# A change to a kernel

A Trainium2 kernel in raw Bass. Each change is traced through the code before it is run; then its result is given, and at the end why.

## The inputs

From the reference program:

~~~python
D_MODEL = 1024
BATCH = 1
SEQ = 512
DEPTH = 2
HEAD_DIM = 64
A_HEADS = 6
A_PAIRS = ((128, 1), (512, 4), (2048, 16))
B_HEADS = 4
B_QK_DIM = 32
B_V_DIM = 2 * B_QK_DIM
C_HEADS = 6
C_Q_LORA = 256
C_KV_LORA = 128
C_NOPE = 64
C_ROPE = 32
C_V = 64
ROPE_THETA = 10000.0
MIX_WIDTH = (A_HEADS + B_HEADS + C_HEADS) * HEAD_DIM
A_COLS = 3 * A_HEADS * HEAD_DIM
B_COLS = B_HEADS * (2 * 2 * B_QK_DIM + B_V_DIM)
C_COLS = C_Q_LORA + C_KV_LORA + C_ROPE
IN_COLS = A_COLS + B_COLS + C_COLS
NUM_BUCKETS = 32
MAX_DISTANCE = 2048
BIAS_HEADS = A_HEADS + B_HEADS
FF_DIM = -(-8 * D_MODEL // (3 * 256)) * 256
Q_BLOCK = 128
DEEPNORM_ALPHA = (2 * DEPTH) ** 0.25
DEEPNORM_BETA = (8 * DEPTH) ** -0.25
LN_EPS = 1e-5
LATENT_EPS = 1e-6
SUBLN_EPS = 1e-5
DEPTH_2 = 1
GRID_W = 64
CTX_LEN = 256
RET_HEADS = 4
RET_QK_DIM = 256
RET_V_DIM = 512
RET_CHUNK = 128
CONV_DIM = D_MODEL
CONV_WIDTH = 31
D_FF = 2816
ROPE_BASE = 10000.0
EPS = 1e-6
N_MOD = 9
RET_QK_W = RET_HEADS * RET_QK_DIM
def setup_inputs(seed=0):
    out = dict(first_inputs(seed))
    for name, value in second_inputs(seed + 1).items():
        if name != "x":
            out[name + "_2"] = value
    return out
def setup_inputs(seed=0):
    import zlib
    import numpy as np
    out = dict(_drawn_inputs(seed))
    spreads = {}
    factors = {'q_norm_g': 6.09, 'kv_norm_g': 3.589}
    for name, (base, spread) in spreads.items():
        noise = np.random.default_rng([zlib.crc32(name.encode()), seed]).standard_normal(out[name].shape)
        drawn = base * np.exp(spread * noise) if base else spread * noise
        out[name] = __import__('jax').numpy.asarray(drawn.astype(out[name].dtype))
    for name, factor in factors.items():
        out[name] = (out[name] * factor).astype(out[name].dtype)
    return out
~~~

## The kernel

This version passes the check below. Parts that the changes do not touch are left out, as marked.

~~~python
import math
from contextlib import ExitStack
import numpy as np
import concourse.bass as bass
from concourse import mybir
F32 = mybir.dt.float32
F32R = mybir.dt.float32r
ALU = mybir.AluOpType
ACT = mybir.ActivationFunctionType
ADD, SUB, MUL, MAX, MIN = ALU.add, ALU.subtract, ALU.mult, ALU.max, ALU.min
D = 1024
S = 512
SC = 256
DEPTH = 2
FF = 2816
ALPHA = (2 * DEPTH) ** 0.25
HIDDEN = [range(0, 6), range(6, 12), range(12, 17), range(17, 22)]
# ... lines 18 to 24 stand in the diff
VOFF = {}
NVEC = 0
for _name, _n in VECS:
    VOFF[_name] = NVEC
    NVEC += _n
def cols(first, n):
    return [range(first + 128 * i, first + 128 * i + 128) for i in range(n)]
def weight_plan():
# ... lines 33 to 49 stand in the diff
        t = cols(0, 6)
        for i in range(3):
            panel(("qkA", i), "w_in", l, range(8), t[2 * i:2 * i + 2])
# ... lines 53 to 69 left out
        vn = []
        for h in range(0, 6, 2):
            vn.append(list(range(128 * h + 64, 128 * h + 128)) + list(range(128 * h + 192, 128 * h + 256)))
# ... lines 73 to 81 stand in the diff
        for i in range(2):
            panel(("v", h, i), "w_in_2", 0, range(4 * i, 4 * i + 4), cols(2048 + 512 * h, 4))
        panel(("cv", 2 * h), "w_in_2", 0, range(8), [cols(6144 + 256 * h, 1)[0], cols(7168 + 256 * h, 1)[0]])
# ... lines 85 to 91 left out
    for f in range(0, 8, 2):
        panel(("gb", f), "w_in_2", 0, range(8), cols(9216 + 128 * f, 2))
    for f in range(0, 8, 2):
# ... lines 95 to 101 stand in the diff
        assert p["blocks"] <= 16
        p["at"] = at
        at += p["blocks"] * 128 * 128
    return plan, at
def lay_weights(inputs):
    plan, size = weight_plan()
    out = np.zeros(size, np.float32)
    for p in plan:
        srcs = p["src"] if isinstance(p["src"], tuple) else (p["src"],) * len(p["tiles"])
        view = out[p["at"]:p["at"] + p["blocks"] * 16384].reshape(128, len(p["ks"]), len(p["tiles"]), 128)
        k0, nk = p["ks"][0], len(p["ks"])
        for t, (src, cs) in enumerate(zip(srcs, p["tiles"])):
            w = inputs[src][p["layer"]][128 * k0:128 * (k0 + nk)]
            pad = sum(c < 0 for c in cs)
            if isinstance(cs, range):
                part = w[:, cs[0]:cs[-1] + 1]
            else:
                part = w[:, np.asarray(cs[pad:])]
# ... lines 120 to 158 left out
class Lane:
    def __init__(self, sem):
        self.sem, self.n, self.ops, self.seen = sem, 0, [], {}
    def wait(self, tokens):
        for t in tokens:
            if t is None or t == ():
                continue
            if isinstance(t, list):
                self.wait(t)
            elif self.seen.get(id(t[0]), 0) < t[1]:
                self.seen[id(t[0])] = t[1]
                self.ops.append(("wait", t[0], t[1]))
    def run(self, op, w, signal=True):
        self.wait(w)
# ... lines 173 to 176 left out
        self.ops.append(("op", op, self.sem, 1))
        return (self.sem, self.n)
    def last(self):
        return (self.sem, self.n)
    def replay(self, eng):
        for o in self.ops:
            if o[0] == "wait":
# ... lines 184 to 188 left out
class Slot:
    def __init__(self, ap):
        self.ap, self.tokens, self.taken = ap, [], False
    @property
    def free(self):
        return self.tokens
    @free.setter
    def free(self, tokens):
        self.tokens, self.taken = tokens, False
class Ring:
    def __init__(self, slots):
        self.slots, self.i = [x if isinstance(x, Slot) else Slot(x) for x in slots], 0
    def next(self):
        for _ in self.slots:
            s = self.slots[self.i % len(self.slots)]
            self.i += 1
            if not s.taken:
                break
        assert not s.taken
        s.taken = True
        return s
def build(nc, a, out, stop=None):
    plan, _ = weight_plan()
# ... lines 212 to 214 left out
    with ctx:
        def sb(name, shape, kb, dt=F32):
            return nc.alloc_sbuf_tensor_at(name, shape, dt, offset=base + int(kb * KB))
        def sem(name):
            return ctx.enter_context(nc.semaphore(name))
        PE, AC, VE, GP, SP = (Lane(sem("s_" + n)) for n in ("pe", "act", "dve", "pool", "sp"))
        banks = [ctx.enter_context(nc.psum_tensor(f"ps{i}", [128, 512], F32)) for i in range(8)]
        PB = Ring([b[:, :] for b in banks[:4]])
        OB = Ring([b[:, :] for b in banks[4:]])
        AB = Ring(PB.slots + OB.slots[:2])
        ZB = Ring(OB.slots[2:])
        def act(o, i, func, w, scale=1.0, bias=0.0, accum=None):
            if accum is None:
                return AC.run(lambda e: e.activation(o, i, func, bias=bias, scale=scale), w)
            return AC.run(lambda e: e.activation(o, i, func, bias=bias, scale=scale, accum_out=accum), w)
        def copy(L, o, i, w):
            if L is AC:
                return act(o, i, ACT.Copy, w)
            return L.run(lambda e: e.tensor_copy(o, i), w)
        def tt(o, x, y, op, w, L=VE):
            return L.run(lambda e: e.tensor_tensor(o, x, y, op), w)
        def ts(o, x, s1, op0, w, s2=None, op1=None, L=VE):
            if op1 is None:
                return L.run(lambda e: e.tensor_scalar(o, x, s1, None, op0), w)
            return L.run(lambda e: e.tensor_scalar(o, x, s1, s2, op0, op1), w)
        def stt(o, x, s, y, op0, op1, w):
            return VE.run(lambda e: e.scalar_tensor_tensor(out=o, in0=x, scalar=s, in1=y, op0=op0, op1=op1), w)
        def recip(o, i, w):
            return VE.run(lambda e: e.reciprocal(o, i), w)
        def mm(o, l, r, start, stop, w=(), signal=False):
            return PE.run(lambda e: e.matmul(o, l, r, start=start, stop=stop), w, signal)
        def mm3(o, l, r, start, stop, w=(), signal=False):
            mm(o, l[0], r[0], start, False, w)
            mm(o, l[0], r[1], False, False)
            return mm(o, l[1], r[0], False, stop, signal=signal)
        def dma(L, o, i, w, s, n):
            L.wait(w)
            L.ops.append(("op", lambda e: e.dma_start(o, i), s, 16))
            return (s, 16 * n)
        def raw(ap):
            return ap.bitcast(F32)
        def split(o, i, w):
            t = copy(AC, o[0], i, w)
            return tt(o[1], i, raw(o[0]), SUB, [t, w])
# ... lines 259 to 264 left out
        X = sb("X", [128, 8, 512], 48)
        A1 = (sb("A1h", [128, 8, 512], 64, F32R), sb("A1l", [128, 8, 512], 80, F32R))
        mats = sb("mats", [128, 512], 96)
        ident, flip, ones, half = (mats[:, 128 * i:128 * i + 128] for i in range(4))
        vec = sb("vec", [128, NVEC], 98)
        small = sb("small", [128, 416], 100)
        R = 101.75
        def v(name, i=0, n=1):
            return vec[:, VOFF[name] + i:VOFF[name] + i + n]
        sm_at = [0]
        def sm(n=1):
            sm_at[0] += n
            assert sm_at[0] <= 416
            return small[:, sm_at[0] - n:sm_at[0]]
        s_ld = [sem(f"s_ld{i}") for i in range(12)]
        s_w = [sem(f"s_w{i}") for i in range(2)]
# ... lines 281 to 285 left out
        stream = [p for p in plan if not p["raw"]]
        mods = [p for p in plan if p["raw"]]
        made = []
        def w_panel(q, buf, slot, s, n):
            w = q["blocks"] * 128
            src = bass.AP(wd.tensor, q["at"], [[w, 128], [1, w]])
            p = Panel()
            p.load = dma(SP, buf[:, 0:w], src, slot.free, s, n)
            p.n, p.nt, p.key, p.raw, p.buf = w, len(q["tiles"]), q["key"], q["raw"], buf
            return p
# ... lines 296 to 310 left out
        at = [0]
        def w_take(key):
            i = at[0]
            at[0] += 1
            assert stream[i]["key"] == key, (stream[i]["key"], key)
            w_prep(i)
            w_prep(i + 1)
            return made[i]
        def w_block(p, k, t, n=1):
            o = (k * p.nt + t) * 128
            if p.raw:
                return p.buf[:, o:o + 128 * n]
            return whi[p.i % 2][:, o:o + 128 * n], wlo[p.i % 2][:, o:o + 128 * n]
        def w_done(p, tok):
            hl[p.i % 2].free = [tok]
            w_load(p.i + 2)
        class Op:
            def __init__(self, pair, n):
                self.pair, self.n, self.tok = pair, n, [None] * 32
                self.read = []
            def at(self, k, lo=0, hi=None):
                hi = self.n if hi is None else hi
                return self.pair[0][:, k, lo:hi], self.pair[1][:, k, lo:hi]
        def product(bank, p, t, op, k0=0, w=(), cs=None):
            nk = p.n // 128 // p.nt
            o = bank.ap[:, 0:op.n] if cs is None else bank.ap[:, cs:cs + op.n]
            tok = None
            for k in range(nk):
                tok = mm3(o, w_block(p, k, t), op.at(k0 + k), k == 0, k == nk - 1,
                          [p.ready, bank.free, op.tok[k0 + k], w] if k == 0 else [op.tok[k0 + k]], k == nk - 1)
            return tok
        def product2(p, op, tiles=(0, 1), order=None):
            order = list(range(p.n // 128 // p.nt)) if order is None else order
            bs = [PB.next() for _ in tiles]
            toks = [None, None]
            for n, k in enumerate(order):
                for i, t in enumerate(tiles):
                    b, last = bs[i], n == len(order) - 1
                    toks[i] = mm3(b.ap[:, 0:op.n], w_block(p, k, t), op.at(k), n == 0, last,
                                  [p.ready, b.free if n == 0 else None, op.tok[k]], last)
            return bs, toks
        def tokens(p, accs, op, k0, k1, cstart):
            tok = None
            for k in range(k0, k1):
                for st, b in enumerate(accs):
                    n = 128 * p.nt
# ... lines 357 to 363 stand in the diff
            return dma(GP, o, i, [], s_ld[nld[0] - 1], 1)
        w_load(0)
        s_x = [sem(f"s_x{i}") for i in range(4)]
# ... lines 367 to 370 left out
        T0 = R + 22
# ... lines 372 to 375 left out
        t_mats = ld(mats[:, :], a["mats"])
        t_vec = ld(vec[:, :], a["vec"])
# ... lines 378 to 383 left out
        eps5, eps6, warm = sm(), sm(), sm()
# ... lines 385 to 388 left out
        for l in range(DEPTH):
# ... lines 390 to 395 left out
            t_nlam.append(ts(nl, df, -LAM_INIT[l], ADD, [t]))
            nlam.append(nl)
            t_sbl.append(ts(sg, v("subln", l), 1.0 - LAM_INIT[l], MUL, [t_vec]))
# ... lines 399 to 410 stand in the diff
        hk = sb("hk", [128, 10, 512], T0 + 18)
        for i in range(2):
            b = PB.next()
# ... lines 414 to 416 left out
        s_g = sem("s_g")
# ... lines 418 to 420 left out
        t_tb = [None] * 10 + [t_caus]
# ... lines 422 to 428 left out
        TMP = None
        RS = None
        def scratch(kb, name):
            nonlocal TMP, RS
            T = sb("tmp_" + name, [128, 4, 512], kb)
            TMP = Ring([T[:, i, :] for i in range(3)])
            RS = Slot(T[:, 3, :])
            hand_over()
            for s in TMP.slots + [RS]:
                s.free = [fence]
        fence = []
        def hand_over():
# ... lines 441 to 456 stand in the diff
                for _ in range(n):
                    c, s_, tok, q = self.wait.pop(0)
                    self.t = mm(self.b.ap[:, 0:self.n], ones, s_, c == 0, c == self.nch - 1,
                                [self.b.free if c == 0 else None, tok, t_mats], True)
# ... lines 461 to 466 stand in the diff
            b = (bank or PB).next()
            t = None
            for i, s in enumerate(srcs):
# ... lines 470 to 472 left out
        def square_sum(srcs, toks, n, lhs=None, bank=None):
# ... lines 474 to 481 left out
            return b, t
        def rstd(b, t, n, count, eps):
            act(warm, eps5, ACT.Sqrt, [t_e5])
# ... lines 485 to 515 stand in the diff
                ta = stt(q.ap[:, 0:n], src[:, c, 0:n], sc(c), RS.ap[:, 0:n], MUL, MUL, [t, t_sc, q.free])
                if sh is None:
                    op.tok[c] = split(op.at(c), q.ap[:, 0:n], [ta, w])
                else:
# ... lines 520 to 613 stand in the diff
                    for op, hid, add in streams:
                        bs, tb_ = product2(p, hid)
                        for i in range(2):
# ... lines 617 to 631 left out
        VC = sb("VC", [128, 4, 384], 64)
        LQ = (sb("LQh", [128, 2, 512], T0 + 30, F32R), sb("LQl", [128, 2, 512], T0 + 34, F32R))
        LK = (sb("LKh", [128, 1, 512], T0 + 38, F32R), sb("LKl", [128, 1, 512], T0 + 40, F32R))
        KR = sb("KR", [128, 512], T0 + 42)
        PP = sb("PP", [128, 4, 512], T0 + 44)
        PT = sb("PT", [128, 2, 13, 128], T0 + 52)
        HA = sb("HA", [128, 3, 512], T0 + 65)
        LR = HA[:, 1:3, :]
        HID = (sb("HIDh", [128, 6, 512], T0, F32R), sb("HIDl", [128, 6, 512], T0 + 12, F32R))
# ... lines 641 to 646 stand in the diff
            opA1.tok[c] = split(opA1.at(c), X[:, c, :], [x_tok[c]])
        evac_flip = [0]
        def copy_out(o, i, w):
# ... lines 650 to 653 left out
        for l in range(DEPTH):
# ... lines 655 to 666 left out
            for n in range(3):
                p = w_take(("qkA", n))
                bs, tb_ = product2(p, opA1)
# ... lines 670 to 684 left out
            def scores(qk, i):
                qap, kap, toks = qk
# ... lines 687 to 869 left out
            t_qc, t_kc, t_vc = [None] * 6, [None] * 6, [None] * 4
            def kcol(h):
                return KC[h // 3][:, h % 3, :]
            def third_kind():
                p = w_take(("uq",))
                sc = 96 ** -0.5
                for h in range(6):
# ... lines 877 to 881 left out
                    tv = stt(q2.ap[64:96, :], b.ap[64:96, :], -sc, rope[64:96, 0, :], MUL, MUL, [t, ta, q2.free])
# ... lines 883 to 898 left out
                for s4 in range(4):
# ... lines 900 to 902 left out
                    t_vc[s4] = copy_out(VC[:, s4, :], b.ap[:, 0:384], [t, over])
                    b.free = [t_vc[s4]]
                    yield
# ... lines 906 to 918 stand in the diff
                for i in range(2):
                    b, t = bs[i], tb_[i]
                    xt_[f + i] = stt(X[:, f + i, :], X[:, f + i, :], ALPHA, b.ap, MUL, ADD, [t, x_tok[f + i]])
                    b.free = [xt_[f + i]]
                    total.push(f + i, xt_[f + i])
# ... lines 924 to 934 stand in the diff
                    op.tok[c] = split_plus(op.at(c), q.ap, v("ln", g0 + 8 + c), [ta, read])
                    q.free = [op.tok[c]]
# ... lines 937 to 943 stand in the diff
            sil = Ring([SIL[:, i, :] for i in range(2)])
            for s_ in sil.slots:
                s_.free = [fence]
            acc_tok = list(h_tok)
            def add_first(f, b, t, g):
                if g == 0:
                    acc_tok[f] = stt(X[:, f, :], X[:, f, :], ALPHA, b.ap, MUL, ADD, [t, acc_tok[f], opN.tok[f]])
# ... lines 951 to 983 stand in the diff
            t = tt(la, la, dec, MAX, [t])
            t = act(la, la, ACT.Exp, [t], scale=-1.0)
            t = ts(lb, la, 2.0, ADD, [t])
# ... lines 987 to 993 left out
            t = tt(lc, lc, la, MUL, [t])
            tmn = ts(ld_, dec, 0.0, MIN, [t_vec])
            t = stt(lg, lc, -2.0, ld_, MUL, ADD, [t, tmn])
# ... lines 997 to 1019 stand in the diff
                xa[f] = stt(X[:, f, :], b.ap, gain[:, f:f + 1], X[:, f, :], MUL, ADD, [t, xa[f], tg])
                return xa[f]
# ... lines 1022 to 1035 stand in the diff
            for s_ in TMP.slots + [RS]:
                s_.free = [fence, t_spill]
            O_ = sb("O_", [128, 4, 512], 48)
            DT = sb("DT", [128, 896], R)
            DC = sb("DC", [128, 640], R + 3.5)
            YR = sb("YR", [128, 8, 512], R + 24)
# ... lines 1042 to 1052 left out
            XT = sb("XT", [128, 896], R + 100.25)
            RP = sb("RP", [128, 144], R + 103.75)
            s_c2 = sem("s_c2")
# ... lines 1056 to 1066 left out
            s_cv = [sem(f"s_cv{i}") for i in range(2)]
            t_cv = [None] * 8
# ... lines 1069 to 1120 left out
            for h in range(HEADS):
# ... lines 1122 to 1219 left out
                for c in range(4):
# ... lines 1221 to 1224 left out
                    tv = tt(q.ap, q.ap, O_[:, c, :], MUL, [ta, t_o[c]])
# ... lines 1226 to 1257 left out
            SGB = sb("SGB", [128, 8, 512], R + 40)
            CV = sb("CV", [128, 8, 512], R + 56)
            YO = (sb("YOh", [128, 8, 512], R + 72, F32R), sb("YOl", [128, 8, 512], R + 88, F32R))
            scratch(R, "d")
            for s_ in TMP.slots + [RS]:
                s_.free = [fence]
            s_cr = sem("s_cr")
            t_cvr = dma(GP, CV[:, :, :], a["scv"], [t_cv, fence], s_cr, 1)
# ... lines 1266 to 1287 stand in the diff
                for i in range(2):
                    b, t = bs[i], tb_[i]
                    c = f + i
# ... lines 1291 to 1316 stand in the diff
            s_out = sem("s_out")
            t_fin = [dma(SP, out[:, c, :], X[:, c, :], [x_tok[c]], s_out, c + 1) for c in range(8)][-1]
        SP.wait([t_fin])
        block = ctx.enter_context(nc.Block())
        @block.sync
        def _(eng):
            SP.replay(eng)
        @block.gpsimd
        def _(eng):
            GP.replay(eng)
        @block.scalar
        def _(eng):
            AC.replay(eng)
        @block.tensor
        def _(eng):
            PE.replay(eng)
        @block.vector
        def _(eng):
# ... lines 1335 to 1340 left out
    def put(name, cols_, at=0):
# ... lines 1342 to 1349 left out
    for name, src, n in (("nf1", "norm_ffn1_2", 8), ("nmix", "norm_mix_2", 8), ("nf2", "norm_ffn2_2", 8),
                         ("gn", "ret_gn_w_2", 16), ("convb", "conv_b_2", 8), ("clnw", "conv_ln_w_2", 8),
                         ("clnb", "conv_ln_b_2", 8)):
# ... lines 1353 to 1365 left out
def kernel(**inputs):
# ... lines 1367 to 1373 left out
    aps["scv"] = nc.dram_tensor("scv", (128, 8, 512), F32).ap()
# ... lines 1375 to 1379 left out
~~~

## The check

Each version is built for the chip and then run in the instruction-level simulator with its race detector on. The run must end, and the outputs must be finite and agree with the reference within bounds. A version can fail by a data race, a semaphore race, a deadlock, NaN or inf, wrong values, a read of memory that it has not written, or a refusal by the build. The simulator fills memory that was never written with NaN and refuses most reads of bytes that still belong to an earlier tile.

## Change 1, to the kernel above

~~~diff
--- before.py
+++ after.py
@@ -18,7 +18,8 @@
 CONV_W = 31
 HEADS = 4
 NEG = 1e30
-FILL_A, FILL_B = 1.6, 0.9
+FILL_A, FILL_B, FILL_C = 1.6, 0.9, 1.8
+MODS_C, MODS_0 = 48, 16
 LAM_INIT = [0.8 - 0.6 * math.exp(-0.3 * l) for l in range(DEPTH)]
 VECS = [("bmod", 72), ("ln", 64), ("qg", 4), ("kvg", 2), ("subln", 2), ("nf1", 8), ("nmix", 8), ("nf2", 8),
         ("fin", 8), ("gn", 16), ("convw", 8 * CONV_W), ("convb", 8), ("clnw", 8), ("clnb", 8), ("decay", 8)]
@@ -33,17 +34,12 @@
     plan = []
     def panel(key, src, layer, ks, tiles, raw=False):
         plan.append({"key": key, "src": src, "layer": layer, "ks": list(ks), "tiles": tiles, "raw": raw})
-    mod = [0]
-    def mod_panel():
-        if mod[0] < 36:
-            panel(("mod", mod[0]), "w_mod_2", 0, range(8), cols(256 * mod[0], 2), raw=True)
-            mod[0] += 1
-    def ffn(name, gate, up, down, layer, gcol, ucol, mods):
+    for m in range(36):
+        panel(("mod", m), "w_mod_2", 0, range(8), cols(256 * m, 2), raw=True)
+    def ffn(name, gate, up, down, layer, gcol, ucol):
         for g, js in enumerate(HIDDEN):
             for j in js:
                 panel((name, "gu", j), (gate, up), layer, range(8), [cols(gcol + 128 * j, 1)[0], cols(ucol + 128 * j, 1)[0]])
-                if mods:
-                    mod_panel()
             for f in range(0, 8, 2):
                 panel((name, "down", g, f), down, layer, js, cols(128 * f, 2))
     for l in range(DEPTH):
@@ -73,9 +69,8 @@
         panel(("ukv",), "w_ukv", l, range(1), kn + vn)
         for f in range(0, 8, 2):
             panel(("wo", f), "w_o", l, range(8), cols(128 * f, 2))
-        ffn(("ffn", l), "w_gate", "w_up", "w_down", l, 0, 0, True)
-    assert mod[0] == 36
-    ffn(("ffn1",), "w_ffn1_in_2", "w_ffn1_in_2", "w_ffn1_out_2", 0, 0, FF, False)
+        ffn(("ffn", l), "w_gate", "w_up", "w_down", l, 0, 0)
+    ffn(("ffn1",), "w_ffn1_in_2", "w_ffn1_in_2", "w_ffn1_out_2", 0, 0, FF)
     for h in range(HEADS):
         panel(("q", h), "w_in_2", 0, range(8), cols(256 * h, 2))
         panel(("k", h), "w_in_2", 0, range(8), cols(1024 + 256 * h, 2))
@@ -95,7 +90,7 @@
         panel(("co", f), "w_conv_out_2", 0, range(8), cols(128 * f, 2))
     for f in range(0, 8, 2):
         panel(("wout", f), "w_out_2", 0, range(8), cols(128 * f, 2))
-    ffn(("ffn2",), "w_ffn2_in_2", "w_ffn2_in_2", "w_ffn2_out_2", 0, 0, FF, False)
+    ffn(("ffn2",), "w_ffn2_in_2", "w_ffn2_in_2", "w_ffn2_out_2", 0, 0, FF)
     at = 0
     for p in plan:
         p["blocks"] = len(p["ks"]) * len(p["tiles"])
@@ -357,7 +352,6 @@
                     tok = mm3(b.ap[:, 0:n], op.at(k, 128 * st, 128 * st + 128), w_block(p, k - k0, 0, p.nt),
                               k == 0, k == 7, [p.ready, b.free if k == 0 else None, op.tok[k]], k == k1 - 1)
             return tok
-        bg = []
         nld = [0]
         def ld(o, i):
             nld[0] += 1
@@ -399,12 +393,7 @@
             sbl.append(sg)
         csil = sm(16)
         t_csil = act(csil, cc, ACT.Silu, [t_cc])
-        cs4 = sb("cs4", [128, 8, 4], 100 + 1.625, F32R)
         csv = csil.rearrange("p (k n) -> p k n", n=2)
-        t_ = copy(VE, cs4[:, :, 0:2], csv, [t_csil])
-        t_cs4 = tt(cs4[:, :, 2:4], csv, raw(cs4[:, :, 0:2]), SUB, [t_])
-        sum4 = sm(2)
-        t_sum4 = tt(sum4[0:4, :], ident[0:4, 0:2], ident[0:4, 2:4], ADD, [t_mats])
         MOD = sm(144)
         t_mod = [None] * 36
         grow = sb("grow", [10, 640], T0 + 49)
@@ -441,16 +430,33 @@
             nonlocal fence
             fence = [PE.last(), AC.last(), VE.last(), GP.last()]
         class Stat:
-            def __init__(self, n, nch, square, src, ring=None, lag=2):
-                self.lag = lag
-                self.n, self.nch, self.square, self.src, self.wait, self.b = n, nch, square, src, [], (ring or OB).next()
+            def __init__(self, n, nch, square, src, ring=None, lag=2, acc=None):
+                self.lag, self.acc = lag, acc
+                self.n, self.nch, self.square, self.src, self.wait = n, nch, square, src, []
+                self.b = None if acc else (ring or OB).next()
+                self.ta = None
             def push(self, c, tok):
+                n = self.n
+                if self.acc:
+                    o = self.acc.ap[:, 0:n]
+                    if self.square and c == 0:
+                        self.ta = act(o, self.src(c), ACT.Square, [tok, self.acc.free])
+                    elif self.square:
+                        q = TMP.next()
+                        t = act(q.ap[:, 0:n], self.src(c), ACT.Square, [tok, q.free])
+                        self.ta = tt(o, o, q.ap[:, 0:n], ADD, [self.ta, t], L=GP)
+                        q.free = [self.ta]
+                    elif c == 0:
+                        self.ta = tok
+                    else:
+                        self.ta = tt(o, self.src(0) if c == 1 else o, self.src(c), ADD, [self.ta, tok, self.acc.free], L=GP)
+                    return
                 if len(self.wait) >= self.lag:
                     self.flush(1)
                 if self.square:
                     q = TMP.next()
-                    ta = act(q.ap[:, 0:self.n], self.src(c), ACT.Square, [tok, q.free])
-                    self.wait.append((c, q.ap[:, 0:self.n], ta, q))
+                    ta = act(q.ap[:, 0:n], self.src(c), ACT.Square, [tok, q.free])
+                    self.wait.append((c, q.ap[:, 0:n], ta, q))
                 else:
                     self.wait.append((c, self.src(c), tok, None))
             def flush(self, n):
@@ -461,6 +467,11 @@
                     if q is not None:
                         q.free = [self.t]
             def done(self):
+                if self.acc:
+                    self.b = OB.next()
+                    self.t = mm(self.b.ap[:, 0:self.n], ones, self.acc.ap[:, 0:self.n], True, True,
+                                [self.b.free, self.ta, t_mats], True)
+                    self.acc.free = [self.t]
                 self.flush(len(self.wait))
                 return self.b, self.t
         def col_sum(srcs, toks, n, lhs=None, bank=None):
@@ -485,31 +496,37 @@
             t = act(RS.ap[:, 0:n], b.ap[:, 0:n], ACT.Sqrt, [t, RS.free, t_e5, t_e6], scale=1.0 / count, bias=eps)
             b.free = [t]
             return recip(RS.ap[:, 0:n], RS.ap[:, 0:n], [t])
-        def layer_norm(src, nch, n, toks, eps, emit, total=None):
+        def layer_norm(src, nch, n, toks, eps, emit, total=None, gap=None):
             cnt = 128 * nch
             if total is None:
                 total = Stat(n, nch, False, lambda c: src[:, c, 0:n])
                 for c in range(nch):
                     total.push(c, toks[c])
             b, t = total.done()
+            if gap:
+                gap(2)
             sq = Stat(n, nch, True, lambda c: src[:, c, 0:n])
             for c in range(nch):
                 tc = stt(src[:, c, 0:n], b.ap[:, 0:n], -1.0 / cnt, src[:, c, 0:n], MUL, ADD, [t, toks[c]])
                 sq.push(c, tc)
             b.free = [tc]
             b, t = sq.done()
+            if gap:
+                gap(4)
             t = rstd(b, t, n, cnt, eps)
             last = None
             for c in range(nch):
                 last = emit(c, t)
             RS.free = [VE.last()]
             return last
-        def rms_mod(src, op, nch, n, toks, eps, sc, sh, w=(), t_sc=None, total=None):
+        def rms_mod(src, op, nch, n, toks, eps, sc, sh, w=(), t_sc=None, total=None, gap=None):
             if total is None:
                 total = Stat(n, nch, True, lambda c: src[:, c, 0:n])
                 for c in range(nch):
                     total.push(c, toks[c])
             b, t = total.done()
+            if gap:
+                gap(5)
             t = rstd(b, t, n, 128 * nch, eps)
             for c in range(nch):
                 q = TMP.next()
@@ -520,94 +537,102 @@
                     op.tok[c] = split_plus(op.at(c), q.ap[:, 0:n], sh(c), [ta, w])
                 q.free = [op.tok[c]]
             RS.free = [VE.last()]
-        mod_at, mod_made = [0], []
+        mod_made = []
         s_md = [sem(f"s_md{i}") for i in range(2)]
-        mraw, mhl = [Slot(None), Slot(None)], Slot(None)
+        mraw = [Slot(None), Slot(None)]
         MW = [sb(f"MW{i}", [128, 2048], T0 + 28 + 8 * i) for i in range(2)]
-        MH = (sb("MWh", [128, 2048], T0 + 44, F32R), sb("MWl", [128, 2048], T0 + 52, F32R))
-        def mod_load(limit):
+        mrow = Ring([sb("mrow", [2, 256], T0 + 83)[:, :]])
+        mod_limit, mod_n, mod_wait = [0], [0], []
+        def mod_load():
             m = len(mod_made)
-            if m < limit:
-                p = w_panel(mods[m], MW[m % 2], mraw[m % 2], s_md[m % 2], m // 2 + 1)
-                mod_made.append(p)
-        def mod_prep(m, limit):
-            if m < limit:
-                h = copy(AC, MH[0][:, :], MW[m % 2][:, :], [mod_made[m].load, mhl.free])
-                t = tt(MH[1][:, :], MW[m % 2][:, :], raw(MH[0][:, :]), SUB, [h, mod_made[m].load, mhl.free])
-                mod_made[m].ready = t
-                mraw[m % 2].free = [t]
-                mod_load(limit)
-        def mod_begin(limit):
-            mraw[0].free, mraw[1].free, mhl.free = [fence], [fence], [fence]
-            for r in mrow.slots:
-                r.free = [fence]
-            mod_load(limit)
-            mod_load(limit)
-            mod_prep(mod_at[0], limit)
-        def mod_step(limit):
-            m = mod_at[0]
-            if m >= limit:
-                return
-            p = mod_made[m]
-            b = PB.next()
-            t = None
-            for k in range(8):
-                for part in MH:
-                    t = mm(b.ap[0:4, 0:256], cs4[:, k, :], part[:, 256 * k:256 * k + 256],
-                           k == 0 and part is MH[0], k == 7 and part is MH[1], [p.ready, b.free, t_cs4], k == 7)
-            mhl.free = [t]
-            mod_at[0] += 1
-            r = mrow.next()
-            r.free = [copy(AC, r.ap, b.ap[0:4, 0:256], [t, r.free])]
-            b.free = r.free
-            mod_prep(m + 1, limit)
-            mod_turn()
-            mod_wait.append((m, r, r.free))
-            if mod_at[0] == limit:
-                mod_turn()
-        mrow = Ring([sb(f"mrow{i}", [4, 256], T0 + 60 + i)[:, :] for i in range(2)])
-        mod_wait = []
+            if m < mod_limit[0]:
+                mod_made.append(w_panel(mods[m], MW[m % 2], mraw[m % 2], s_md[m % 2], m // 2 + 1))
+        def mod_begin(limit, guard):
+            mod_limit[0] = limit
+            for s_ in mraw + mrow.slots:
+                s_.free = [guard]
+            mod_load()
+            mod_load()
         def mod_turn():
             if not mod_wait:
                 return
             m, r, tr = mod_wait.pop(0)
-            b = PB.next()
+            b = AB.next()
             for tl in range(2):
-                t = mm(b.ap[:, 2 * tl:2 * tl + 2], r.ap[:, 128 * tl:128 * tl + 128], sum4[0:4, :], True, True,
-                       [tr, b.free, t_sum4], tl == 1)
+                t = mm(b.ap[:, 2 * tl:2 * tl + 2], r.ap[:, 128 * tl:128 * tl + 128], ident[0:2, 0:2], True, True,
+                       [tr, b.free, t_mats], tl == 1)
             r.free = [t]
             for tl in range(2):
                 d = MOD[:, 4 * m + 2 * tl:4 * m + 2 * tl + 2]
                 t_mod[m] = ts(d, b.ap[:, 2 * tl:2 * tl + 2], v("bmod", 2 * m + tl), ADD, [t, t_vec])
             b.free = [t_mod[m]]
+        def mod_parts():
+            for m in range(36):
+                p = mod_made[m]
+                b = AB.next()
+                for k in range(8):
+                    t = mm(b.ap[0:2, 0:256], csv[:, k, :], p.buf[:, 256 * k:256 * k + 256], k == 0, k == 7,
+                           [p.load, b.free, t_csil], k == 7)
+                    if k % 2 and k < 7:
+                        yield
+                mraw[m % 2].free = [t]
+                mod_turn()
+                r = mrow.next()
+                tr = copy(VE, r.ap, b.ap[0:2, 0:256], [t, r.free])
+                b.free = [tr]
+                mod_wait.append((m, r, tr))
+                mod_n[0] = m + 1
+                mod_load()
+                yield
+        mod_gen = mod_parts()
+        def mod_fill(n=4 * 36):
+            for _ in range(n):
+                if mod_n[0] >= mod_limit[0]:
+                    break
+                next(mod_gen)
+            if mod_n[0] >= mod_limit[0]:
+                mod_turn()
+        def mod_filler(n):
+            for _ in range(n):
+                mod_fill(1)
+                yield
         def mod(i, c, who):
             k = 2 * (8 * i + c) + who
             return MOD[:, k:k + 1]
-        def ffn(name, streams, silu_tmp, limit=0, last=None):
+        def gated(p, stream, jj, silu_tmp):
+            op, hid, add = stream
+            n = op.n
+            if n == 512:
+                (bg_, bu), (t1, t2) = product2(p, op)
+                gate, up = bg_.ap, bu.ap
+            else:
+                bg_ = bu = PB.next()
+                for i in range(2):
+                    for k in range(8):
+                        t1 = mm3(bg_.ap[:, 256 * i:256 * i + n], w_block(p, k, i), op.at(k), k == 0, k == 7,
+                                 [p.ready, bg_.free, op.tok[k]], k == 7)
+                        if k % 2:
+                            yield
+                t2 = t1
+                gate, up = bg_.ap[:, 0:n], bg_.ap[:, 256:256 + n]
+            q = silu_tmp.next()
+            ta = act(q.ap[:, 0:n], gate, ACT.Silu, [t1, q.free])
+            tv = tt(q.ap[:, 0:n], q.ap[:, 0:n], up, MUL, [ta, t2])
+            bg_.free, bu.free = [tv], [tv]
+            hid.tok[jj] = split(hid.at(jj), q.ap[:, 0:n], [tv, hid.read])
+            q.free = [hid.tok[jj]]
+            yield
+        def ffn(name, streams, silu_tmp, last=None, early=(), between=None):
             for g, js in enumerate(HIDDEN):
+                if g == 2 and between:
+                    between()
                 for jj, j in enumerate(js):
-                    p = w_take((name, "gu", j))
-                    tail = None
-                    for op, hid, add in streams:
-                        n = op.n
-                        if n == 512:
-                            (bg_, bu), (t1, t2) = product2(p, op)
-                            gate, up = bg_.ap, bu.ap
-                        else:
-                            bg_ = bu = PB.next()
-                            t1 = product(bg_, p, 0, op, cs=0)
-                            t2 = product(bg_, p, 1, op, cs=256, w=[t1])
-                            t1 = t2
-                            gate, up = bg_.ap[:, 0:n], bg_.ap[:, 256:256 + n]
-                        tail = t2
-                        q = silu_tmp.next()
-                        ta = act(q.ap[:, 0:n], gate, ACT.Silu, [t1, q.free])
-                        tv = tt(q.ap[:, 0:n], q.ap[:, 0:n], up, MUL, [ta, t2])
-                        bg_.free, bu.free = [tv], [tv]
-                        hid.tok[jj] = split(hid.at(jj), q.ap[:, 0:n], [tv, hid.read])
-                        q.free = [hid.tok[jj]]
-                    w_done(p, tail)
-                    mod_step(limit)
+                    done = j < len(early)
+                    p = early[j] if done else w_take((name, "gu", j))
+                    for stream in streams[:1] if done else streams:
+                        for _ in gated(p, stream, jj, silu_tmp):
+                            pass
+                    w_done(p, PE.last())
                 for f in range(0, 8, 2):
                     p = w_take((name, "down", g, f))
                     t = None
@@ -641,6 +666,35 @@
         SIL = sb("SIL", [128, 2, 512], T0 + 24)
         scratch(T0 + 71, "a")
         nm, le, rl = sm(24), sm(24), sm(24)
+        HC = sb("HC", [128, 8, 256], R)
+        HIDC = (sb("HIDCh", [128, 6, 256], R + 8, F32R), sb("HIDCl", [128, 6, 256], R + 14, F32R))
+        HIDM = (sb("HIDMh", [128, 6, 512], R + 24, F32R), sb("HIDMl", [128, 6, 512], R + 36, F32R))
+        UC1 = (sb("UC1h", [128, 8, 256], R + 66, F32R), sb("UC1l", [128, 8, 256], R + 74, F32R))
+        SIL2 = sb("SIL2", [128, 2, 512], R + 82)
+        opC, hidm, hidc = Op(UC1, 256), Op(HIDM, 512), Op(HIDC, 256)
+        s_hc = sem("s_hc")
+        MODv = MOD.rearrange("p (i c w) -> p i c w", c=8, w=2)
+        m1, m1c, m2, m2c, m3, g1, g1c, g3 = (sm(8) for _ in range(8))
+        def t_m(i):
+            return t_mod[4 * i:4 * i + 4]
+        def scaled(o, name, i, who):
+            return stt(o, MODv[:, i, :, who], 1.0, v(name, 0, 8), ADD, MUL, [t_m(i), t_vec])
+        def halved(o, i, who):
+            return ts(o, MODv[:, i, :, who], 0.5, MUL, [t_m(i)])
+        def col(ap):
+            return lambda c: ap[:, c:c + 1]
+        def context():
+            rms_mod(HC, opC, 8, 256, [t_hc] * 8, eps6, col(m1c), lambda c: mod(0, c, 1), w=[fence], t_sc=[t1b, t_m(0)])
+        def early_context():
+            for jj in range(2):
+                early.append(w_take((("ffn1",), "gu", jj)))
+                yield from gated(early[jj], (opC, hidc, None), jj, sil)
+        def gap(n):
+            for i in range(n):
+                if i % 3 == 2:
+                    mod_fill(1)
+                else:
+                    next(fill, None)
         opA1 = Op(A1, 512)
         x_tok = list(t_x)
         for c in range(8):
@@ -906,13 +960,14 @@
                 w_done(p, t)
             attend([[(mrows(QB, h, m), mrows(KB_, h, m), [t_qb[h // 2], t_kb[h // 2]]) for m in range(2)] for h in range(4)],
                    VB, t_vb, lambda h: (6 + h, t_tb[6 + h]), sub_norm, third_kind(), FILL_B)
+            mod_begin((MODS_0, 36)[l], [PE.last(), AC.last(), VE.last(), GP.last()])
             attend([[(QC[:, h, :], kcol(h), [t_qc[h], t_kc[h]])] for h in range(6)],
-                   VC, t_vc, lambda h: (10, t_tb[10]), to_heads)
+                   VC, t_vc, lambda h: (10, t_tb[10]), to_heads, mod_filler(MODS_C), FILL_C)
             t = PE.last()
             for c in range(3):
                 opH.tok[c] = split(opH.at(c), HA[:, c, :], [ha_tok[c], t])
             xt_ = [None] * 8
-            total = Stat(512, 8, False, lambda c: X[:, c, :])
+            total = Stat(512, 8, False, lambda c: X[:, c, :], acc=RS)
             for f in range(0, 8, 2):
                 p = w_take(("wo", f))
                 bs, tb_ = product2(p, opH, order=[3, 4, 5, 6, 7, 0, 1, 2])
@@ -924,11 +979,12 @@
                 w_done(p, t)
             t_heads_read = t
             opN = Op(A1, 512)
-            def ln_emit(g0, op, toks, read):
+            def ln_emit(g0, op, toks, read, push=None):
                 def emit(c, t):
                     if op is None:
                         ta = stt(X[:, c, :], X[:, c, :], v("ln", g0 + c), RS.ap, MUL, MUL, [t, t_vec])
-                        toks[c] = ts(X[:, c, :], X[:, c, :], v("ln", g0 + 8 + c), ADD, [ta])
+                        toks[c] = act(X[:, c, :], X[:, c, :], ACT.Identity, [ta, t_vec], bias=v("ln", g0 + 8 + c))
+                        push(c, toks[c])
                         return
                     q = TMP.next()
                     ta = stt(q.ap, X[:, c, :], v("ln", g0 + c), RS.ap, MUL, MUL, [t, t_vec, q.free])
@@ -937,7 +993,7 @@
                     toks[c] = tt(X[:, c, :], raw(op.at(c)[0]), raw(op.at(c)[1]), ADD, [op.tok[c]], L=GP)
                 return emit
             h_tok = [None] * 8
-            layer_norm(X, 8, 512, xt_, eps5, ln_emit(32 * l, opN, h_tok, [t_heads_read]), total)
+            layer_norm(X, 8, 512, xt_, eps5, ln_emit(32 * l, opN, h_tok, [t_heads_read]), total, mod_fill)
             hand_over()
             hid = Op(HID, 512)
             hid.read = [fence]
@@ -951,33 +1007,29 @@
                 else:
                     acc_tok[f] = tt(X[:, f, :], X[:, f, :], b.ap, ADD, [t, acc_tok[f]])
                 return acc_tok[f]
-            limit = (22, 36)[l]
-            mod_begin(limit)
-            total = Stat(512, 8, False, lambda c: X[:, c, :])
-            ffn(("ffn", l), [(opN, hid, add_first)], sil, limit, {512: total.push})
+            total = Stat(512, 8, False, lambda c: X[:, c, :], acc=RS)
+            if l + 1 == DEPTH:
+                t_hc = dma(GP, HC[:, :, :], a["ctxT"], [fence], s_hc, 1)
+                t1b, t1a = scaled(m1c, "nf1", 1, 1), scaled(m1, "nf1", 1, 0)
+            ffn(("ffn", l), [(opN, hid, add_first)], sil, {512: total.push}, between=context if l + 1 == DEPTH else None)
             x_tok = [None] * 8
             if l + 1 < DEPTH:
                 opA1 = Op(A1, 512)
-                layer_norm(X, 8, 512, acc_tok, eps5, ln_emit(32 * l + 16, opA1, x_tok, [PE.last()]), total)
+                layer_norm(X, 8, 512, acc_tok, eps5, ln_emit(32 * l + 16, opA1, x_tok, [PE.last()]), total, mod_fill)
+                mod_fill()
             else:
-                layer_norm(X, 8, 512, acc_tok, eps5, ln_emit(32 * l + 16, None, x_tok, None), total)
+                sil = Ring([SIL2[:, i, :] for i in range(2)])
+                for s_ in sil.slots:
+                    s_.free = [fence]
+                hidc.read = [fence]
+                early = []
+                fill = early_context()
+                tot_x = Stat(512, 8, True, lambda c: X[:, c, :], lag=2)
+                layer_norm(X, 8, 512, acc_tok, eps5, ln_emit(32 * l + 16, None, x_tok, None, tot_x.push), total, gap)
         if stop == 1:
             s_out = sem("s_out")
             t_fin = dma(SP, out, X[:, :, :], [x_tok], s_out, 1)
         else:
-            MODv = MOD.rearrange("p (i c w) -> p i c w", c=8, w=2)
-            t_m = list(t_mod)
-            def scaled(name, i, who):
-                o = sm(8)
-                return o, stt(o, MODv[:, i, :, who], 1.0, v(name, 0, 8), ADD, MUL, [t_m, t_vec])
-            def halved(i, who):
-                o = sm(8)
-                return o, ts(o, MODv[:, i, :, who], 0.5, MUL, [t_m])
-            def col(ap):
-                return lambda c: ap[:, c:c + 1]
-            (m1, t1a), (m1c, t1b), (m2, t2a), (m2c, t2b), (m3, t3a) = (
-                scaled("nf1", 1, 0), scaled("nf1", 1, 1), scaled("nmix", 4, 0), scaled("nmix", 4, 1), scaled("nf2", 7, 0))
-            (g1, t1c), (g1c, t1d), (g3, t3b) = halved(2, 0), halved(2, 1), halved(8, 0)
             dec = v("decay", 0, 8)
             la, lb, lc, ld_, lg, nlg, b256, b512 = (sm(8) for _ in range(8))
             t = ts(la, dec, -1.0, MUL, [t_vec])
@@ -997,23 +1049,16 @@
             t = ts(nlg, lg, -1.0, MUL, [t])
             ts(b256, lg, 256.0, MUL, [t])
             t_lg = ts(b512, lg, 512.0, MUL, [t])
-            scratch(R + 92, "b")
-            HC = sb("HC", [128, 8, 256], R)
-            UC = (sb("UCh", [128, 8, 256], R + 8, F32R), sb("UCl", [128, 8, 256], R + 16, F32R))
-            HIDM = (sb("HIDMh", [128, 6, 512], R + 24, F32R), sb("HIDMl", [128, 6, 512], R + 36, F32R))
-            HIDC = (sb("HIDCh", [128, 6, 256], R + 48, F32R), sb("HIDCl", [128, 6, 256], R + 54, F32R))
-            SIL2 = sb("SIL2", [128, 2, 512], R + 60)
-            s_hc = sem("s_hc")
-            t_hc = dma(GP, HC[:, :, :], a["ctxT"], [fence], s_hc, 1)
             opX = Op(A1, 512)
-            opC = Op(UC, 256)
-            rms_mod(X, opX, 8, 512, x_tok, eps6, col(m1), lambda c: mod(0, c, 0), w=[PE.last()], t_sc=[t1a, t_m])
-            rms_mod(HC, opC, 8, 256, [t_hc] * 8, eps6, col(m1c), lambda c: mod(0, c, 1), w=[fence], t_sc=[t1b, t_m])
-            hidm, hidc = Op(HIDM, 512), Op(HIDC, 256)
-            hidm.read, hidc.read = [fence], [fence]
-            sil = Ring([SIL2[:, i, :] for i in range(2)])
-            for s_ in sil.slots:
-                s_.free = [fence]
+            rms_mod(X, opX, 8, 512, x_tok, eps6, col(m1), lambda c: mod(0, c, 0), w=[PE.last()], t_sc=[t1a, t_m(0)],
+                    total=tot_x, gap=gap)
+            mod_fill()
+            for _ in fill:
+                pass
+            hand_over()
+            t1c, t1d, t3b = halved(g1, 2, 0), halved(g1c, 2, 1), halved(g3, 8, 0)
+            t2a, t2b, t3a = scaled(m2, "nmix", 4, 0), scaled(m2c, "nmix", 4, 1), scaled(m3, "nf2", 7, 0)
+            hidm.read = [fence]
             xa = list(x_tok)
             ca = [t_hc] * 8
             def add_x(f, b, t, g, gain, tg):
@@ -1022,14 +1067,15 @@
             def add_c(f, b, t, g):
                 ca[f] = stt(HC[:, f, :], b.ap[:, 0:256], g1c[:, f:f + 1], HC[:, f, :], MUL, ADD, [t, ca[f], t1d])
                 return ca[f]
-            tot_x = Stat(512, 8, True, lambda c: X[:, c, :], lag=1)
+            tot_x = Stat(512, 8, True, lambda c: X[:, c, :], acc=RS)
             tot_c = Stat(256, 8, True, lambda c: HC[:, c, :], lag=1)
-            ffn(("ffn1",), [(opX, hidm, lambda f, b, t, g: add_x(f, b, t, g, g1, t1c)), (opC, hidc, add_c)], sil, 0,
-                {512: tot_x.push, 256: tot_c.push})
+            ffn(("ffn1",), [(opX, hidm, lambda f, b, t, g: add_x(f, b, t, g, g1, t1c)), (opC, hidc, add_c)], sil,
+                {512: tot_x.push, 256: tot_c.push}, early)
             read1 = PE.last()
+            UC = (sb("UCh", [128, 8, 256], R + 8, F32R), sb("UCl", [128, 8, 256], R + 16, F32R))
             opU, opUC = Op(A1, 512), Op(UC, 256)
-            rms_mod(X, opU, 8, 512, xa, eps6, col(m2), lambda c: mod(3, c, 0), w=[read1], t_sc=[t2a, t_m], total=tot_x)
-            rms_mod(HC, opUC, 8, 256, ca, eps6, col(m2c), lambda c: mod(3, c, 1), w=[read1], t_sc=[t2b, t_m], total=tot_c)
+            rms_mod(X, opU, 8, 512, xa, eps6, col(m2), lambda c: mod(3, c, 0), w=[read1], t_sc=[t2a, t_m(3)], total=tot_x)
+            rms_mod(HC, opUC, 8, 256, ca, eps6, col(m2c), lambda c: mod(3, c, 1), w=[read1], t_sc=[t2b, t_m(3)], total=tot_c)
             s_sx = sem("s_sx")
             t_spill = dma(GP, a["sx"], X[:, :, :], [xa], s_sx, 1)
             scratch(56, "c")
@@ -1266,22 +1312,31 @@
             s_xr = sem("s_xr")
             t_xr = dma(GP, X[:, :, :], a["sx"], [t_spill, fence], s_xr, 1)
             t_sg = [None] * 8
-            for f in range(0, 8, 2):
-                p = w_take(("gb", f))
-                for i in range(2):
-                    b = PB.next()
-                    t = product(b, p, i, opU)
-                    t_sg[f + i] = act(SGB[:, f + i, :], b.ap, ACT.Sigmoid, [t, fence, t_cv])
-                    b.free = [t_sg[f + i]]
-                w_done(p, t)
-            t_u = t
-            opCv = Op(A1, 512)
+            gb_at = [0]
+            def gate_b(n=2):
+                f = gb_at[0]
+                if f < 8:
+                    gb_at[0] += 2
+                    p = w_take(("gb", f))
+                    bs, tb_ = product2(p, opU)
+                    for i in range(2):
+                        b, t = bs[i], tb_[i]
+                        t_sg[f + i] = act(SGB[:, f + i, :], b.ap, ACT.Sigmoid, [t, fence, t_cv])
+                        b.free = [t_sg[f + i]]
+                    w_done(p, t)
+            opCv = Op(YO, 512)
             def conv_norm(c, t):
                 ta = stt(CV[:, c, :], CV[:, c, :], v("clnw", c), RS.ap, MUL, MUL, [t, t_vec])
                 ta = act(CV[:, c, :], CV[:, c, :], ACT.Silu, [ta, t_vec], bias=v("clnb", c))
-                opCv.tok[c] = split(opCv.at(c), CV[:, c, :], [ta, t_u])
-            layer_norm(CV, 8, 512, [t_cvr] * 8, eps6, conv_norm)
-            opY = Op(YO, 512)
+                opCv.tok[c] = split(opCv.at(c), CV[:, c, :], [ta, fence])
+            gate_b()
+            total = Stat(512, 8, False, lambda c: CV[:, c, :], acc=RS)
+            for c in range(8):
+                total.push(c, t_cvr)
+            gate_b()
+            layer_norm(CV, 8, 512, [t_cvr] * 8, eps6, conv_norm, total, gate_b)
+            t_u = PE.last()
+            opY = Op(A1, 512)
             for f in range(0, 8, 2):
                 p = w_take(("co", f))
                 bs, tb_ = product2(p, opCv)
@@ -1291,26 +1346,28 @@
                     tv = tt(SGB[:, c, :], SGB[:, c, :], b.ap, MUL, [t, t_sg[c]])
                     b.free = [tv]
                     tv = tt(YR[:, c, :], YR[:, c, :], SGB[:, c, :], ADD, [tv, yr_tok[c]])
-                    opY.tok[c] = split(opY.at(c), YR[:, c, :], [tv, fence])
+                    opY.tok[c] = split(opY.at(c), YR[:, c, :], [tv, t_u])
                 w_done(p, t)
             xa = [t_xr] * 8
+            tot_x = Stat(512, 8, True, lambda c: X[:, c, :], acc=RS)
             for f in range(0, 8, 2):
                 p = w_take(("wout", f))
                 bs, tb_ = product2(p, opY)
                 for i in range(2):
                     b, t = bs[i], tb_[i]
-                    xa[f + i] = stt(X[:, f + i, :], b.ap, mod(5, f + i, 0), X[:, f + i, :], MUL, ADD, [t, t_xr, t_m])
+                    xa[f + i] = stt(X[:, f + i, :], b.ap, mod(5, f + i, 0), X[:, f + i, :], MUL, ADD, [t, t_xr, t_m(5)])
                     b.free = [xa[f + i]]
+                    tot_x.push(f + i, xa[f + i])
                 w_done(p, t)
-            scratch(R + 92, "e")
+            hand_over()
             opX = Op(A1, 512)
-            rms_mod(X, opX, 8, 512, xa, eps6, col(m3), lambda c: mod(6, c, 0), w=[PE.last()], t_sc=[t3a, t_m])
-            hidm = Op(HIDM, 512)
+            rms_mod(X, opX, 8, 512, xa, eps6, col(m3), lambda c: mod(6, c, 0), w=[PE.last()], t_sc=[t3a, t_m(6)], total=tot_x)
             hidm.read = [fence]
+            sil = Ring([SIL2[:, i, :] for i in range(2)])
             for s_ in sil.slots:
                 s_.free = [fence]
-            total = Stat(512, 8, True, lambda c: X[:, c, :])
-            ffn(("ffn2",), [(opX, hidm, lambda f, b, t, g: add_x(f, b, t, g, g3, t3b))], sil, 0, {512: total.push})
+            total = Stat(512, 8, True, lambda c: X[:, c, :], acc=RS)
+            ffn(("ffn2",), [(opX, hidm, lambda f, b, t, g: add_x(f, b, t, g, g3, t3b))], sil, {512: total.push})
             b, t = total.done()
             t = rstd(b, t, 512, 1024, eps6)
             x_tok = [stt(X[:, c, :], X[:, c, :], v("fin", c), RS.ap, MUL, MUL, [t, t_vec]) for c in range(8)]
~~~

### Trace

1. The diff, hunk by hunk.
- Constants: `FILL_C`, `MODS_C = 48`, `MODS_0 = 16`.
- Plan: the 36 raw mod panels come first and `ffn` loses its mod panels.
- `cs4` and `sum4` go. `bg` goes.
- `Stat` gets `acc`, an SBUF accumulator (RS) added to on GP, with its OB bank taken only in `done`.
- `layer_norm` and `rms_mod` get `gap`.
- Mod code: fp32 matmuls from MW0/MW1 directly, one `mrow` at T0+83, and a generator using AB banks.
- `gated` is split out of `ffn`, which gains `early` and `between`.
- HC, HIDC, HIDM, UC1 and SIL2 are allocated earlier.
- Attention C gets a mod filler. The final norm of layer 1 gets `early_context`.
- Conv tail: `gate_b`, with opCv in YO and opY in A1. Scratch "b" and "e" go.

2. Plan offsets. `mods = [p for p in plan if p["raw"]]` keeps order 0..35. `stream` drops the raw panels, so its key order is unchanged. `at` is recomputed for both the layout and the reader. Closed.

3. Small columns. `sum4` frees 2. The eight `sm(8)` vectors replace the 5+3 made by `scaled` and `halved`. The total does not grow past 416.

4. Mod generator. One panel yields at k=1, 3, 5 and at its end, so 4 steps. With limit 16, `mod_begin` loads panels 0 and 1. After m=0, `mraw[0].free=[t]` and `mod_load` loads panel 2 with value 16*2 on `s_md[0]`. Panel 15 is the eighth on `s_md[1]`, value 128. Panel 16 is the ninth on `s_md[0]`, value 144, and waits for `guard`, which holds PE's last. PE has waited on each earlier load, so the increments never mix.

5. Can the generator reach `mod_made[16]` too early? `mod_n[0] = m + 1` is set before the last yield, and `mod_fill` breaks at the limit. Layer 0 ends in `mod_fill()` with up to 144 steps, so all 16 are drained. Layer 1 runs 16..35 and drains before `t1c`. Closed.

6. `mrow` has one slot. For m=1, `mod_turn()` pops row 0 and sets `r.free=[t]` before `mrow.next()`. At the limit `mod_fill` turns out the last row. The assert on `taken` never fires. The turn multiplies `r.ap[2,128]` by `ident[0:2,0:2]`, giving [128,2] in fp32. The two start=True matmuls use disjoint columns and neither is added to later, so the cleared bits do no harm (the Trainium skill's PSUM page: `first_mm` clears bits, not data).

7. MOD readers. `t_m(i)` takes `t_mod[4i:4i+4]`. `context` needs i=0 and 1, panels 0..7, finished in layer 0. i=2, 4, 7 and 8 are read after the full `mod_fill()`. Closed.

8. PSUM banks. Mod holds one AB slot across yields. `Ring.next` skips taken slots. In the last norm of layer 1, OB may hold `tot_x`, the sum bank, the square bank and at worst one mod bank: 4 of 4. `gated` holds one PB bank and a turn takes one more, from AB's six. In layer-1 ffn a held PB bank leaves three for `product2`, which needs two. How many AB banks `attend` keeps is left out.

9. TMP has 3 slots. `tot_x` with lag 2 holds two. The emit with op None uses none, and `gated` uses SIL2. `tot_c` with lag 1 holds one while the X loop uses one at a time. Closed.

10. RS as accumulator. Non-square: c=0 keeps the token. c=1 writes RS from X0+X1 with `acc.free`. c=2..7 wait `self.ta`. `done` multiplies by ones and sets `acc.free=[t]`, and `rstd` waits `RS.free`. Does `context` overwrite a live sum? It runs at g==2 and leaves `RS.free=[VE.last()]`. The hook into `last` lies in left-out lines, but a push before the final group would sum incomplete columns, which the passing version also had to avoid. GP operands are all SBUF, so the rule against PSUM holds. Each GP add waits the previous GP token, as the Trainium skill's GPSIMD page asks where cores differ.

11. Space, in KiB from base. HC R..R+8, HIDC R+8..20, HIDM R+24..48, MW R+50..66, UC1 R+66..82, SIL2 R+82..86, scratch "a" R+93..101, mrow R+105..106. Layer-1 HID is R+22..46 and SIL R+46..50, disjoint from HC, HIDC, MW and UC1, all live during that ffn. HIDM overlaps HID but `hidm.read=[fence]` follows a new `hand_over()`. UC at R+8 overlaps HIDC and is written with `w=[read1]`. Closed.

12. Top of memory. mrow ends at 101.75+106 = 207.75 KiB = 212,736 bytes above `base`. Against 208 KiB (212,992 bytes), 256 bytes remain for `base`. Its value is left out. The earlier printed top was RP at 206.0625 KiB. Possible, not shown.

13. MW during attention C. MW0 and MW1 cover T0+28..44, over LQ, LK and KR (T0+30..44). Those feed `third_kind`, traced before `mod_begin`, whose guard holds all four engines' last tokens. PP starts at T0+44, disjoint. Who owns T0+28..30, and where QC and KC lie, is left out.

14. `early_context`. Say ffn1's gu 0 is stream index j. `w_take` of j preps j+1. `w_take` of j+1 calls `w_prep(j+2)`, though `w_load(j+2)` comes only from `w_done(early[0])`, later in ffn. So `made[j+2]` does not exist yet. If `w_prep` returns when its index is beyond `made`, nothing happens, and after both `w_done` calls the take of j+2 preps it and j+3. The last panel of the stream already requires some guard for an index past the end. Whether it tests `made` or `stream` is left out. The halves whi/wlo of j and j+1 stay intact until the X stream has read them.

15. ffn1 with `early`. j=0,1 run `streams[:1]`, the X stream only. `hidc.tok[0..1]` were set by `gated` on the same `hidc`. HIDC is written with `hidc.read=[fence]`, after attention. Closed.

16. Conv tail. `gate_b` runs twice directly and twice as gap, so f=0, 2, 4, 6: all four gb panels, before "co". `t_u = PE.last()` then guards A1 for opY. YO writes follow `t_cvr`, which waits `[t_cv, fence]`. In ffn2, HIDM and SIL2 overlap YR, SGB and YO, and a fresh `hand_over()` precedes them. TMP "d" at R..R+8 meets neither. Closed.

17. Deadlock. Every token a lane waits on comes from an operation traced earlier, the SP loads included, so no cycle forms.

18. Weighing. No printed line yields a fault. The riskiest new access is the early take with its `w_prep(j+2)`, followed by the 256-byte margin and MW's first 2 KiB. For the weight halves, the closing line is `w_done(p, PE.last())`, which alone frees them. The forecast is a pass, with the unseen guard as the main doubt, and a build refusal as the way it would fail.

Verdict before the run: it passes the check (chance of passing: 73 in 100).

### Result

The version passed the check.

## Why change 1 passed

A near version read memory that it had not written, or went out of bounds:

~~~text
RuntimeError: Attempt to read data for sbuf tensor mrow1_73 (id: 30) accessed memory that's potentially conflicting with
  - PT_90 (line 212, 
~~~

From that version to this one:

~~~diff
--- before.py
+++ after.py
@@ -542,5 +542,5 @@
         mraw = [Slot(None), Slot(None)]
         MW = [sb(f"MW{i}", [128, 2048], T0 + 28 + 8 * i) for i in range(2)]
-        mrow = Ring([sb(f"mrow{i}", [2, 256], T0 + 63 + i)[:, :] for i in range(2)])
+        mrow = Ring([sb("mrow", [2, 256], T0 + 83)[:, :]])
         mod_limit, mod_n, mod_wait = [0], [0], []
         def mod_load():
~~~

The easiest place to break was the row buffer of the mod filler. `mod_filler(MODS_C)` now runs inside the third attention, so `mrow` is written and read while attention buffers may be live. `PT` is `[128, 2, 13, 128]` fp32 at `T0 + 52`: 13,312 bytes, T0+52 to T0+65 KiB. The near version put two 1 KiB rows at `T0 + 63 + i`, both inside `PT`. The message names exactly that pair, `mrow1` and `PT`: a read of `mrow1` met bytes that conflict with `PT`. The guard `[PE.last(), AC.last(), VE.last(), GP.last()]` is taken before the attention is traced, so it cannot cover `PT` accesses made during it.

The passing line is `mrow = Ring([sb("mrow", [2, 256], T0 + 83)[:, :]])`. It covers T0+83 to T0+84, above `PT`, `HA` (to T0+71) and scratch "a" (T0+71 to T0+79). With one slot, `mod_turn()` before `mrow.next()` releases the row in time.

The kernel before the change also had rows inside `PT`, at `T0 + 60 + i`, but used them only in the feed-forward part, with `r.free = [fence]` set after `hand_over()`. The deciding rule comes from the code's addresses and the simulator's message: most reads of bytes still belonging to another tensor are refused.

The trace in hindsight. The forecast was right. One detail is false and harmless: step 11 counts HIDC among the buffers live during the layer-1 feed-forward, but `early_context` first writes it only after that feed-forward, in the `gap` of the `rms_mod` of X. Steps 6 and 11 came nearest: one row slot that is released in time, placed at R+105 to R+106. Yet step 11 left `PT` and `HA` out of its list, and step 13 compared MW with `PP` but never compared `mrow` with `PT`, so the risk that the near version shows was closed only by an address, not named. Steps 8, 10, 12, 13 and 14 rested partly on left-out lines: banks in `attend`, the `last` hook, `base`, the owner of T0+28 to T0+30, and the guard in `w_prep`. The pass settles for the simulator that 207.75 KiB above `base` fits and that the early take builds and runs. A chip was not run.

To carry over. When background work moves from one phase into another in a kernel with hand-placed addresses, compare the byte range of each of its buffers, small rows included, with every buffer live in the new phase. A guard taken before that phase does not order accesses made during it.
